# A change to a kernel

A Trainium2 kernel in Tile for eight cores. Each change is traced through the code before it is run; then its result is given, and at the end why.

## The inputs

From the reference program:

~~~python
D_MODEL = 1024
BATCH = 1
SEQ = 2048
DEPTH = 1
CHUNK = 64
Q_BLOCK = 128
EPS = 1e-6
MASK_VALUE = -1e30
MIN_FORGET = 1e-6
D_MIX = D_MODEL
S5_WIDTH = D_MIX // 4
DIFF_WIDTH = 3 * D_MIX // 8
HGRN_WIDTH = D_MIX - S5_WIDTH - DIFF_WIDTH
S5_GROUP = 16
S5_GROUPS = S5_WIDTH // S5_GROUP
S5_STATE = 64
S5_DT_MIN = 1e-3
S5_DT_MAX = 1e-1
DIFF_HEADS = 6
DIFF_VDIM = DIFF_WIDTH // DIFF_HEADS
DIFF_QKDIM = DIFF_VDIM // 2
HGRN_HEADS = 6
HGRN_DIM = HGRN_WIDTH // HGRN_HEADS
D_FF = 2816
CONV_WIDTH = 3
IN_SIZES = (S5_WIDTH,
            DIFF_WIDTH, DIFF_WIDTH, DIFF_WIDTH,
            HGRN_WIDTH, HGRN_WIDTH, HGRN_WIDTH, HGRN_WIDTH)
D_IN = sum(IN_SIZES)
kernel_name = "hybrid_s5_diffattn_hgrn2_convffn"
_first_inputs = setup_float32
_narrow_inputs = setup_float32
~~~

The reference program's inputs, by name, type and shape, before any split over the cores:

~~~text
x: bfloat16 [1, 2048, 1024]
norm_mix_g: bfloat16 [1, 1024]
w_in: bfloat16 [1, 1024, 2944]
s5_lambda_re: bfloat16 [1, 16, 64]
s5_lambda_im: bfloat16 [1, 16, 64]
s5_log_step: bfloat16 [1, 16]
s5_b_re: bfloat16 [1, 16, 64, 16]
s5_b_im: bfloat16 [1, 16, 64, 16]
s5_c_re: bfloat16 [1, 16, 16, 64]
s5_c_im: bfloat16 [1, 16, 16, 64]
s5_d: bfloat16 [1, 256]
s5_w_glu: bfloat16 [1, 256, 256]
diff_lambda_q1: bfloat16 [1, 32]
diff_lambda_k1: bfloat16 [1, 32]
diff_lambda_q2: bfloat16 [1, 32]
diff_lambda_k2: bfloat16 [1, 32]
diff_subln_g: bfloat16 [1, 64]
hgrn_lb_logits: bfloat16 [1, 384]
hgrn_norm_g: bfloat16 [1, 64]
w_out: bfloat16 [1, 1024, 1024]
norm_ffn_g: bfloat16 [1, 1024]
w_up: bfloat16 [1, 1024, 2816]
w_gate: bfloat16 [1, 1024, 2816]
conv_w: bfloat16 [1, 3, 2816]
conv_b: bfloat16 [1, 2816]
w_down: bfloat16 [1, 2816, 1024]
final_norm_g: bfloat16 [1024]
~~~

## The kernel

This version passes the check below. Parts that the changes do not touch are left out, as marked.

~~~python
import math
import ml_dtypes
import numpy as np
from concourse import mybir
import concourse.bass as bass
BF = mybir.dt.bfloat16
F32 = mybir.dt.float32
I32 = mybir.dt.int32
U16 = mybir.dt.uint16
ACT = mybir.ActivationFunctionType
ALU = mybir.AluOpType
AX = mybir.AxisListType
NC = 8
D = 1024
EPS = 1e-6
H = 6
C_U, C_Q, C_K, C_V = 0, 256, 640, 1024
C_HQ, C_HF, C_HI, C_HG = 1408, 1792, 2176, 2560
KW = H * 256
VW = H * 65
VX = 2 * VW + H
NT = 22
SLOPES = [2.0 ** (-8.0 * (i + 1) / H) for i in range(H)]
LEVELS = [64, 32, 16, 8]
def bf16(v):
    import struct
    u = struct.unpack("<I", struct.pack("<f", v))[0]
# ... lines 28 to 34 stand in the diff
    p = np.arange(128)
    rm = np.zeros((NC, 128, 512), np.float32)
    f32c = np.zeros((NC, 128, 16), np.float32)
    mk = np.zeros((NC, 128, H, 128), np.float32)
    qtab = np.zeros((NC, 1, KW), np.float32)
    for c in range(NC):
        q = p % 64
        i = 8 * q + c
        j = np.arange(512)
        R = np.maximum(j[None, :] - i[:, None], 0).astype(np.float64)
        R += np.where(j[None, :] >= 64 * (q[:, None] // 8) + 64, 1e30, 0.0)
        rm[c] = R
        iq = 8 * np.arange(16) + c
        dist = np.maximum(p[:, None] - iq[None, :], 0)
        vis = (p[:, None] < 64) | (np.arange(16)[None, :] >= 8)
# ... lines 50 to 55 stand in the diff
        f32c[c, :, 0:8] = (np.arange(8) < c)[None, :]
        f32c[c, :, 8:16] = 1.0 - f32c[c, :, 0:8]
    kaug = np.ones((6, NC, H, 256), np.float32)
    t = np.arange(256)
    for c in range(NC):
        jhi, jlo = 256 * c + 128 * (t // 128), t % 128
        for rr, v in enumerate((jhi, jlo, jhi, jlo)):
            kaug[rr, c] = v
    bfs = np.zeros((128, TBW + 768), np.float32)
    bfs[:, 0:128] = np.eye(128)
    t = np.arange(128)
    for li, hf in enumerate(LEVELS):
        m = (t[None, :] // hf == p[:, None] // hf + 1) & ((p[:, None] // hf) % 2 == 0)
        bfs[:, 128 + 128 * li:256 + 128 * li] = m
    bfs[:, 640:768] = M29 * ((t[None, :] // 8 == p[:, None] // 8) & (t[None, :] >= p[:, None]))
    z = np.zeros((H, 4, 32))
    for h in range(H):
# ... lines 73 to 76 left out
        for b in (32, 96):
            bfs[b:b + 2, 768 + h] = s1
            bfs[b + 2:b + 4, 768 + h] = s2
    bfs[:, ZO:ZO + 768] = z.reshape(1, -1)
    bfs[:, 1286:1292] = bfs[:, 768:774]
    bfs[[36, 100], 1286:1292] = 0.0
    for c in range(2):
        b = 64 * c
        bfs[b:b + 32, 774 + b:774 + b + 64] = 1.0
        bfs[b:b + 32, 902 + b + 36] = 1.0
# ... lines 87 to 92 stand in the diff
    ax = ("core_a", "core_b", "hbm")
    return {
        "s5_lambda_re": (None, ax, None),
        "s5_lambda_im": (None, ax, None),
        "s5_log_step": (None, ax),
        "s5_b_re": (None, ax, None, None),
        "s5_b_im": (None, ax, None, None),
        "s5_c_re": (None, ax, None, None),
        "s5_c_im": (None, ax, None, None),
    }
def kernel(tc, ins, outs):
    nc = tc.nc
    V, A, G, T, S = nc.vector, nc.scalar, nc.gpsimd, nc.tensor, nc.sync
    groups = [list(range(NC))]
# ... lines 107 to 112 left out
    with es:
        cst = es.enter_context(tc.sbuf_pool(name="cst", bufs=1))
        ps1 = es.enter_context(tc.psum_pool(name="ps1", bufs=2))
        ps2 = es.enter_context(tc.psum_pool(name="ps2", bufs=2))
        ps3 = es.enter_context(tc.psum_pool(name="ps3", bufs=2))
        mid = es.enter_context(tc.sbuf_pool(name="mid", bufs=1))
        sm = es.enter_context(tc.sbuf_pool(name="sm", bufs=2))
        def p1(name, shape, dt=F32):
            return ps1.tile(shape, dt, name=name, tag="p1")
        def p2(name, shape, dt=F32):
            return ps2.tile(shape, dt, name=name, tag="p2")
        def p3(name, shape, dt=F32):
            return ps3.tile(shape, dt, name=name, tag="p3")
# ... lines 126 to 142 left out
        atp = atx.enter_context(tc.sbuf_pool(name="atp", bufs=2, side="right"))
        pin = ExitStack()
        wip = pin.enter_context(tc.sbuf_pool(name="wip", bufs=1, side="right"))
        hgt = pin.enter_context(tc.sbuf_pool(name="hgt", bufs=1, side="right"))
        xs = wip.tile([128, 2, D], BF, name="xs", tag="xs")
        tbf = cst.tile([128, TBW], BF, name="tbf")
# ... lines 149 to 152 left out
        def wtile(src, pool=None, after=None):
            t = (pool or wst).tile([128, 8, 256], BF, name="w", tag="w")
            if after is not None:
                G.tensor_copy(t[:, 0, 0:2], after)
            S.dma_start(out=t[:], in_=src)
            return t
        wi = {}
        def load_wi(j):
            n = min(256, 2944 - 256 * j)
            t = wst.tile([128, 8, 256], BF, name="w", tag="w")
            S.dma_start(out=t[:, :, 0:n], in_=w_in[0, :, 256 * j:256 * j + n].rearrange("(k p) f -> p k f", p=128))
            wi[j] = t
        for g in range(2):
            (S if g == 0 else A).dma_start(out=xc[:, g], in_=x[0, bass.ds(pid * 256 + g * 128, 128), :])
        S.dma_start(out=tbf[:], in_=bfd[:, 0:TBW])
        A.dma_start(out=rows1[0:8, :], in_=ins["norm_mix_g"][0, :].rearrange("(a b) -> a b", b=128))
# ... lines 169 to 171 left out
        A.dma_start(out=xs[:], in_=xv[bass.ds(pid, 1), :, :].rearrange("o (g p) d -> p (o g) d", p=128))
        for j in (1, 7, 8, 6, 10, 11, 9, 0):
            load_wi(j)
        sK = wip.tile([128, KW], BF, name="sK")
        sV = wip.tile([128, VX], BF, name="sV")
# ... lines 177 to 180 left out
                (V if b == 32 else G).memset(kK[b:b + 32, r:r + 2].rearrange("p r f -> p (r f)").bitcast(F32), 0.0)
        for b in (32, 96):
            G.dma_start(out=kK[b:b + 6].rearrange("p r f -> p (r f)"), in_=kaugd[:, :])
        G.dma_start(out=tf32[:], in_=f32d[bass.ds(pid, 1), :, :].rearrange("o p f -> p (o f)"))
        ident = tbf[:, 0:128]
        hm = tbf[:, 128:768].rearrange("p (l t) -> p l t", t=128)
        E1 = tbf[:, 774:902]
        Eq = tbf[:, 902:1030]
# ... lines 189 to 194 stand in the diff
        mnot = tf32[:, 8:16]
        kvv = wip.tile([128, KN], F32, name="kvv")
        G.iota(kvv[:, 0:5], [[1, 5]], base=0, channel_multiplier=0, allow_small_or_imprecise_dtypes=True)
        G.iota(kvv[:, 5:69], [[4, 64]], base=4, channel_multiplier=0, allow_small_or_imprecise_dtypes=True)
        ABx = wip.tile([128, 2, 4, 32], BF, name="ABx")
        CAx = wip.tile([128, 2, 8, 32], BF, name="CAx")
        G.memset(ABx[:], 0.0)
        G.memset(CAx[:], 0.0)
        s5p = wip.tile([128, 3], BF, name="s5p")
# ... lines 204 to 207 left out
        braw = wip.tile([128, 2, 16], BF, name="braw")
        craw = wip.tile([32, 2, 64], BF, name="craw")
# ... lines 210 to 219 left out
        T.transpose(pt[:, 0:8], rows1[0:8, :], ident[0:8, 0:8])
# ... lines 221 to 225 left out
        def rms_scale(dst, ss, n, width):
            V.tensor_scalar(ss, ss, 1.0 / width, EPS, op0=ALU.mult, op1=ALU.add)
            G.tensor_tensor(dst, ss, mhalf[:, 0:n], op=ALU.pow)
        epsc = cst.tile([128, 1], F32, name="epsc")
        V.memset(epsc[:], EPS)
        def rms_act(dst, ss, width):
            A.activation(ss, ss, ACT.Ln, scale=1.0 / width, bias=epsc[:])
            A.activation(dst, ss, ACT.Exp, scale=-0.5)
        def norm_transpose(xt, gcol, dst, pool):
            ss = sm.tile([128, 2], F32, name="ss")
            rr = sm.tile([128, 2], F32, name="rr")
            for g in range(2):
                scr = p2("scr", [128, D])
                A.activation(scr[:], xt[:, g, :], ACT.Square, accum_out=ss[:, g:g + 1])
                rms_act(rr[:, g:g + 1], ss[:, g:g + 1], D)
            xnt = pool.tile([128, 2, D], BF, name="xnt", tag="xnt", bufs=1)
            for g in range(2):
                V.tensor_scalar(xnt[:, g, :], xt[:, g, :], rr[:, g:g + 1], None, op0=ALU.mult)
                tp = p1("tp", [128, 8, 128], BF)
                for k in range(8):
                    T.transpose(tp[:, k], xnt[:, g, k * 128:(k + 1) * 128], ident)
                V.tensor_tensor(dst(g), tp[:], gcol.unsqueeze(2).to_broadcast([128, 8, 128]), op=ALU.mult)
        hT = wip.tile([128, 8, 256], BF, name="hT")
        hsT = wip.tile([128, 8, 256], BF, name="hsT", tag="hsT")
        norm_transpose(xc, gmix, lambda g: hT[:, :, g * 128:(g + 1) * 128], wip)
        def proj_fm(col, src, n=256):
            j, o = col // 256, col % 256
            p = p1("pf", [128, 256])
            for k in range(8):
                T.matmul(p[:], lhsT=wi[j][:, k, o:o + 128], rhs=src[:, k, :], start=(k == 0), stop=(k == 7))
            return p
        def proj_tm(col, g, src, n=384):
            p = p1("ptm", [128, n])
            c0 = col
            while c0 < col + n:
                j, o = c0 // 256, c0 % 256
                m = min(256 - o, col + n - c0)
                for k in range(8):
                    T.matmul(p[:, c0 - col:c0 - col + m], lhsT=src[:, k, g * 128:(g + 1) * 128], rhs=wi[j][:, k, o:o + m],
# ... lines 265 to 267 left out
        for b in (32, 96):
            V.memset(sK[b:b + 32].bitcast(F32), 0.0)
        V.memset(sV[:, 0:2 * VW].rearrange("p (a e) -> p a e", e=65)[:, :, 64:65], 1.0)
        Qa = kvp.tile([128, H, 256], BF, name="Qa")
        for b in (32, 96):
            V.tensor_copy(Qa[b:b + 32], qs0[b:b + 32, :].unsqueeze(2).to_broadcast([32, H, 256]))
            A.dma_start(out=Qa[b + 5:b + 6].rearrange("p h t -> p (h t)"), in_=qtd[bass.ds(pid, 1), :, :].rearrange("o p f -> (o p) f"))
        for i in range(3):
            p = proj_fm(C_K + 128 * i, hT)
            for r in range(4):
                h, c = (4 * i + r) // 2, r % 2
                eng = V.tensor_copy if r < 2 else A.copy
                eng(sK[64 * c:64 * c + 32, h * 256:(h + 1) * 256], p[32 * r:32 * r + 32, :])
        for g in range(2):
            p = proj_tm(C_V, g, hT)
            V.tensor_copy(sV[:, g * VW:(g + 1) * VW].rearrange("p (h e) -> p h e", e=65)[:, :, 0:64],
                          p[:].rearrange("p (h e) -> p h e", e=64))
        sq = hgt.tile([128, KW], BF, name="sqk", tag="dl", bufs=2)
# ... lines 286 to 294 left out
        with tc.collective(replica_groups=groups, shared_outs=[kK[:], kV[:]], sems=1) as cc:
            (r_,) = cc.sems
            for c in range(2):
                cc.remote_dma_broadcast_einops(kK[64 * c:64 * c + 32], sK[64 * c:64 * c + 32], remote_sem=r_, repeat="R p f -> S p R f")
            cc.remote_dma_broadcast_einops(kV[:], sV[:], remote_sem=r_, repeat="R p f -> S p R f")
            cc.wait_inc(r_, 48, acquire=[kK[:], kV[:]])
        G.dma_start(out=rows1d[:], in_=ins["s5_d"][0, :].rearrange("(a b) -> a b", b=128))
        G.dma_start(out=rows2[0:8, :], in_=ins["norm_ffn_g"][0, :].rearrange("(a b) -> a b", b=128))
        G.dma_start(out=rows2[8:30, :], in_=ins["conv_b"][0, :].rearrange("(a b) -> a b", b=128))
        G.dma_start(out=rows2[30:96, :], in_=ins["conv_w"][0, :, :].rearrange("w (a b) -> (w a) b", b=128))
        for i, nm in enumerate(("diff_lambda_q1", "diff_lambda_k1", "diff_lambda_q2", "diff_lambda_k2")):
            G.dma_start(out=lamv[:, i], in_=ins[nm][0, :].partition_broadcast(128))
        G.dma_start(out=sublng[:], in_=ins["diff_subln_g"][0, :].partition_broadcast(128))
        G.dma_start(out=hnorm[:], in_=ins["hgrn_norm_g"][0, :].partition_broadcast(128))
# ... lines 309 to 326 left out
        def w1(name, shape, dt=F32):
            return wip.tile(shape, dt, name=name)
# ... lines 329 to 360 left out
        sq = hgt.tile([128, KW], BF, name="sqq", tag="dl", bufs=2)
        qn = wip.tile([128, KW], BF, name="qn", tag="xnt")
        A.activation(sq[:], Qa[:].rearrange("p h t -> p (h t)"), ACT.Square)
        tiny = cst.tile([128, 1], F32, name="tiny")
        V.memset(tiny[:], 1e-30)
        pk1 = p2("pk1", [128, 1024])
        pk2 = p2("pk2", [128, 512])
        for n in range(3):
            T.matmul(pk1[:, n * 512:(n + 1) * 512] if n < 2 else pk2[:], lhsT=Eq, rhs=sq[:, n * 512:(n + 1) * 512], start=True, stop=True)
        for n in range(3):
            qnf = hgt.tile([128, 512], F32, name="qnf", tag="dl", bufs=2)
            A.activation(qnf[:], pk1[:, n * 512:(n + 1) * 512] if n < 2 else pk2[:], ACT.Ln, bias=tiny[:])
            A.activation(qn[:, n * 512:(n + 1) * 512], qnf[:], ACT.Exp, scale=0.5)
        pw = w1("pw", [128, 2, 6])
        for a, b, o in ((0, 5, 0), (68, 69, 5)):
            tt(pw[:, :, o:o + b - a], ph[:, :, a:b], mg[:, a:b].unsqueeze(1).to_broadcast([128, 2, b - a]), ALU.mult)
# ... lines 377 to 382 left out
        tt(den, den, t1_, ALU.add)
        V.reciprocal(den, den)
        V.tensor_scalar(nre, pw[:, 0, 1:2], -1.0, None, op0=ALU.add)
        tt(cre, nre, lre, ALU.mult)
        tt(t1_, pw[:, 1, 1:2], lim, ALU.mult)
        tt(cre, cre, t1_, ALU.add)
# ... lines 389 to 391 left out
        tt(cim, cim, t1_, ALU.subtract)
        tt(cim, cim, den, ALU.mult)
        def cmul(ore, oim, are, aim, bre, bim, t):
            V.tensor_tensor(ore, are, bre, op=ALU.mult)
            V.tensor_tensor(t, aim, bim, op=ALU.mult)
            V.tensor_tensor(ore, ore, t, op=ALU.subtract)
            V.tensor_tensor(oim, are, bim, op=ALU.mult)
            V.tensor_tensor(t, aim, bre, op=ALU.mult)
            V.tensor_tensor(oim, oim, t, op=ALU.add)
        Bb = w1("Bb", [128, 2, 16])
        tb = w1("tb", [128, 16])
        cmul(Bb[:, 0], Bb[:, 1], cre.to_broadcast([128, 16]), cim.to_broadcast([128, 16]), braw[:, 0], braw[:, 1], tb[:])
        Cc = w1("Cc", [128, 2, 16])
        p = p2("ct", [64, 2, 32], BF)
        for i in range(2):
            T.transpose(p[:, i], craw[:, i], ident[0:32, 0:32])
# ... lines 408 to 412 left out
        for K_, O_, src_ in ((4, AB, Bb), (5, CA, Cc)):
            s4 = [128, K_, 16]
            cmul(O_[:, 0], O_[:, 1], pw[:, 0, 0:K_].unsqueeze(2).to_broadcast(s4), pw[:, 1, 0:K_].unsqueeze(2).to_broadcast(s4),
                 src_[:, 0].unsqueeze(1).to_broadcast(s4), src_[:, 1].unsqueeze(1).to_broadcast(s4), tc5[:, 0:K_])
        for e in range(2):
            pp = slice(64 * e, 64 * e + 64)
            cc_ = slice(16 * e, 16 * e + 16)
# ... lines 420 to 423 left out
        p = p2("wbt", [128, 2, 128], BF)
        for i in range(2):
            T.transpose(p[:, i], ABx[:, i].rearrange("p k c -> p (k c)"), ident)
        V.tensor_copy(s5s[:, 0:256], p[:].rearrange("p i n -> p (i n)"))
        p = p2("tpt", [128, 128])
# ... lines 429 to 433 left out
        with tc.collective(replica_groups=groups, shared_outs=[s5sa[:], s5ta[:]], sems=1) as cc:
            (r_,) = cc.sems
            cc.remote_dma_broadcast_einops(s5sa[:], s5s[:], remote_sem=r_, repeat="R p f -> S p R f")
            cc.remote_dma_broadcast_einops(s5ta[:], s5t[:], remote_sem=r_, repeat="R p f -> S p R f")
            cc.wait_inc(r_, 32, acquire=[s5sa[:], s5ta[:]])
        def maxpass(h, Rm, Qbd, Z):
            mx = sm.tile([128, 4], F32, name="mx")
            Cht = wip.tile([128, 1024], F32, name="Ch", tag="xs")
            Ch = Cht[:, 0:512]
            G.tensor_scalar(Ch, Rm[:, 0:512], -2.0 * SLOPES[h], None, op0=ALU.mult)
            mp = sm.tile([128, 4, 2], F32, name="mp")
            for u in (3, 2, 1, 0):
                for b0 in range(0, u + 1, 2):
                    nbk = min(2, u + 1 - b0)
# ... lines 448 to 454 stand in the diff
                        V.tensor_reduce(mp[:, u, 0:1] if b0 == 0 else mp[:, u, 1:2], p[:, 0:512 * npl], axis=AX.X, op=ALU.max)
                    if u == 3 and b0 == 2:
                        V.tensor_tensor(mp[:, u, 0:1], mp[:, u, 0:1], mp[:, u, 1:2], op=ALU.max)
                    if npl < nbk:
                        V.tensor_tensor_reduce(p[:, 512 * npl:512 * nbk], p[:, 512 * npl:512 * nbk], Ch, 1.0,
                                               -3e38 if u == 0 else mp[:, u, 0:1], op0=ALU.add, op1=ALU.max,
                                               accum_out=mx[:, u:u + 1])
            V.tensor_scalar(mx[:], mx[:], -1.0, None, op0=ALU.mult)
            V.tensor_copy(Z[:, h, :, 4], mx[:])
            V.tensor_tensor(Z[:, h, :, 5], mx[:], Z[:, h, :, 4], op=ALU.subtract)
            p = p2("ra", [128, 2, 512])
            for c in range(2):
                for u in range(4):
                    T.matmul(p[64 * c + 32:64 * c + 64, c, u * 64:(u + 1) * 64], lhsT=Z[64 * c:64 * c + 64, h, u],
                             rhs=ident[64 * c:64 * c + 64, 64 * c:64 * c + 64], start=True, stop=True)
            for c in range(2):
                b = 64 * c + 32
                V.tensor_copy(Qa[b:b + 32, h, :], p[b:b + 32, c, 0:256])
        kmx = sm.tile([128, H], F32, name="kmx")
        V.tensor_reduce(kmx[:], kV[:, :, KMC:KMC + H].rearrange("p r h -> p h r"), axis=AX.X, op=ALU.max)
        V.tensor_scalar(kmx[:], kmx[:], 0.25, None, op0=ALU.mult)
        half = cst.tile([128, H], F32, name="half")
        V.memset(half[:], 0.5)
        G.tensor_tensor(kmx[:], kmx[:], half[:], op=ALU.pow)
        pk = wip.tile([128, H, 256], BF, name="pk", tag="hsT")
        for r in range(NC):
            V.tensor_tensor(pk[:, :, 32 * r:32 * r + 32], Qa[:, :, 32 * r:32 * r + 32],
                            kK[:, r].rearrange("p (h a s) -> p h a s", h=H, s=8)[:, :, :, bass.ds(pid, 1)].rearrange("p h a o -> p h (a o)"), op=ALU.mult)
        uq = wip.tile([128, H, 256], BF, name="uq", tag="xs")
        V.tensor_tensor(uq[:], qn[:].rearrange("p (h t) -> p h t", h=H), kmx[:].unsqueeze(2).to_broadcast([128, H, 256]), op=ALU.mult)
        pkf = pk[:].rearrange("p h t -> p (h t)")
        uqf = uq[:].rearrange("p h t -> p (h t)")
        Qaf = Qa[:].rearrange("p h t -> p (h t)")
        pk1 = p2("pk1", [128, 1024])
        pk2 = p2("pk2", [128, 512])
        gp = sm.tile([128, 4], F32, name="gp")
# ... lines 491 to 494 left out
        for o_, a, b in ((pk1[:], 0, 1024), (pk2[:], 1024, 1536)):
            for c in range(2):
                q32 = slice(64 * c + 32, 64 * c + 64)
                V.scalar_tensor_tensor(Qaf[q32, a:b], uqf[q32, a:b], -1.0, o_[q32, :], op0=ALU.mult, op1=ALU.add)
            V.tensor_tensor_reduce(o_, uqf[:, a:b], o_, 1.0, 0.0, op0=ALU.add, op1=ALU.max,
                                   accum_out=gp[:, a // 1024:a // 1024 + 1])
        V.tensor_tensor(gp[:, 2:3], gp[:, 0:1], gp[:, 1:2], op=ALU.max)
        fl = sm.tile([128, 1], BF, name="fl")
        V.tensor_scalar(fl[:], gp[:, 2:3], 66.0, None, op0=ALU.is_gt)
        onec = cst.tile([128, 1], BF, name="onec")
        V.memset(onec[:], 1.0)
        pfl = p2("pfl", [1, 1])
        T.matmul(pfl[:], lhsT=fl[:], rhs=onec[:], start=True, stop=True)
        fli = sm.tile([1, 1], I32, name="fli")
        V.tensor_copy(fli[:], pfl[:])
        def kblk(c, h, j):
            return kK[64 * c:64 * c + 64, j // 2, h * 256 + (j % 2) * 128:h * 256 + (j % 2) * 128 + 128]
# ... lines 512 to 540 stand in the diff
            p = proj_fm(C_HF + 128 * i, hT)
            V.tensor_scalar(ff[:, i], p[:], -40.0, None, op0=ALU.max)
        A.activation(ff[:], ff[:], ACT.Exp, scale=-1.0)
        V.tensor_scalar(ff[:], ff[:], 999999.0, None, op0=ALU.min)
        lf = hgt.tile([128, 3, 256], F32, name="lf", tag="dl", bufs=2)
        A.activation(lf[:], ff[:], ACT.Ln, bias=1.0)
        fo = hgt.tile([128, 768], BF, name="fo", tag="el", bufs=2)
        A.activation(fo[:], lf[:].rearrange("p i t -> p (i t)"), ACT.Exp, scale=-1.0)
        G.tensor_tensor(kk[:].rearrange("p i t -> p (i t)"), ff[:].rearrange("p i t -> p (i t)"), fo[:], op=ALU.mult)
        bb = hgt.tile([128, 3, 256], F32, name="bb")
        ones = cst.tile([128, 1], F32, name="ones")
        V.memset(ones[:], 1.0)
        for i in range(3):
            V.tensor_tensor_scan(bb[:, i], ones[:].to_broadcast([128, 256]), lf[:, i], 0.0, op0=ALU.mult, op1=ALU.subtract)
        for i in range(3):
            p = proj_fm(C_HQ + 128 * i, hT)
            V.tensor_scalar(qq[:, i], p[:], -40.0, None, op0=ALU.max)
# ... lines 558 to 560 left out
        for src in (qq, sg):
            sf_ = src[:].rearrange("p a b -> p (a b)")
            e1 = hgt.tile([128, 768], BF, name="e1", tag="el", bufs=2)
            e2 = hgt.tile([128, 768], F32, name="e2", tag="dl", bufs=2)
            e3 = hgt.tile([128, 768], BF, name="e3", tag="el", bufs=2)
            A.activation(e1[:], sf_, ACT.Exp, scale=-1.0)
            A.activation(e2[:], e1[:], ACT.Ln, bias=1.0)
            A.activation(e3[:], e2[:], ACT.Exp, scale=-1.0)
            V.tensor_tensor(sf_, sf_, e3[:], op=ALU.mult)
        G.tensor_tensor(sg[:].rearrange("p g (h e) -> p (g h) e", e=64), sg[:].rearrange("p g (h e) -> p (g h) e", e=64),
                        hnorm[:].unsqueeze(1).to_broadcast([128, 12, 64]), op=ALU.mult)
# ... lines 572 to 578 left out
        STW = 3 * 64 + 3 + 16
        st = hgp.tile([128, STW], F32, name="st")
        sta = hgp.tile([128, NC, STW], F32, name="sta")
        A.activation(st[:, 192:195], bb[:, :, 255], ACT.Exp)
        bbf = bb[:].rearrange("p i t -> p (i t)")
        kkf = kk[:].rearrange("p i t -> p (i t)")
        qqf = qq[:].rearrange("p i t -> p (i t)")
# ... lines 586 to 589 left out
        def scores(lh, rh, li):
            for e in range(2):
                hp = slice(64 * e, 64 * e + 64)
                for i0, ni in ((0, 2), (2, 1)):
                    p = p1("hs", [128, 4, 128])
                    for i in range(i0, i0 + ni):
                        for g in range(2):
                            ts_ = slice(g * 128, (g + 1) * 128)
                            T.matmul(p[:, (i - i0) * 2 + g], lhsT=lh[hp, i, ts_], rhs=rh[hp, i, ts_], start=True, stop=True)
                    o_ = SM[:, e, i0:i0 + ni].rearrange("p i g t -> p (i g) t")
                    m_ = hm[:, li].unsqueeze(1).to_broadcast([128, 2 * ni, 128])
# ... lines 601 to 604 left out
        dl = hgt.tile([128, 768], F32, name="dl", tag="dl", bufs=2)
        bv = bbf.rearrange("p (n b) -> p n b", b=8)
        G.tensor_tensor(dl[:].rearrange("p (n b) -> p n b", b=8), bv, bv[:, :, 3:4].to_broadcast([128, 96, 8]), op=ALU.subtract)
        XD = hgt.tile([128, 3, 256], BF, name="XD", tag="X", bufs=2)
        XQ = hgt.tile([128, 3, 256], BF, name="XQ", tag="X", bufs=2)
        el = hgt.tile([128, 768], BF, name="el", tag="el", bufs=2)
        A.activation(el[:], dl[:], ACT.Exp, bias=m20[:])
        V.tensor_tensor(XQ[:].rearrange("p i t -> p (i t)"), el[:], qqf, op=ALU.mult)
        el = hgt.tile([128, 768], BF, name="el", tag="el", bufs=2)
        A.activation(el[:], dl[:], ACT.Exp, scale=-1.0)
# ... lines 615 to 617 left out
        el = hgt.tile([128, 768], BF, name="el", tag="el", bufs=2)
        A.activation(el[:], bbf, ACT.Exp)
        V.tensor_tensor(qe[:].rearrange("p i t -> p (i t)"), el[:], qqf, op=ALU.mult)
        ke = hgt.tile([128, 3, 256], BF, name="ke", tag="X", bufs=2)
        el = hgt.tile([128, 768], BF, name="el", tag="el", bufs=2)
        for i in range(3):
            A.activation(el[:, i * 256:(i + 1) * 256], bb[:, i], ACT.Exp, scale=-1.0, bias=bb[:, i, 255:256])
        V.tensor_tensor(ke[:].rearrange("p i t -> p (i t)"), el[:], kkf, op=ALU.mult)
        keT = hgt.tile([128, 2, 384], BF, name="keT", tag="el", bufs=2)
        for g in range(2):
            p = p1("ket", [128, 384], BF)
            for i in range(3):
                T.transpose(p[:, i * 128:(i + 1) * 128], ke[:, i, g * 128:(g + 1) * 128], ident)
# ... lines 631 to 666 left out
        with tc.collective(replica_groups=groups, shared_outs=[sta[:]], sems=1) as cc:
            (r_,) = cc.sems
            cc.remote_dma_broadcast_einops(sta[:], st[:], remote_sem=r_, repeat="R p f -> S p R f")
            cc.wait_inc(r_, 16, acquire=[sta[:]])
        for li, hf in enumerate([128] + LEVELS):
# ... lines 672 to 675 left out
            X = hgt.tile([128, 3, 256], BF, name="X", tag="X", bufs=2)
# ... lines 677 to 707 left out
        S.dma_start(out=wglu[:], in_=ins["s5_w_glu"][0].rearrange("(k p) f -> p k f", p=128))
        def wff_src(i):
            nm = ("w_up", "w_gate")[i % 2]
            return ins[nm][0, :, (i // 2) * 256:(i // 2 + 1) * 256].rearrange("(k p) f -> p k f", p=128)
        wfs = [wtile(wff_src(i)) for i in range(5)]
        post = hgs.enter_context(tc.sbuf_pool(name="hgo", bufs=1))
        sub8 = cst.tile([128, 64], F32, name="sub8")
        V.tensor_scalar(sub8[:], sublng[:], 0.8, None, op0=ALU.mult)
        mixT = atp.tile([128, 8, 256], BF, name="mixT", bufs=1)
        lam = cst.tile([128, 8], F32, name="lam")
# ... lines 718 to 743 left out
        def hgrn_out(sbd):
            Yc = post.tile([128, 2, 384], F32, name="Yc", tag="D")
            for i in range(3):
                for g in range(2):
                    p = pa("ho", [128, 128])
                    T.matmul(p[:], lhsT=qe[:, i, g * 128:(g + 1) * 128], rhs=sbd[:, i], start=True, stop=False)
                    for e in range(2):
                        vs = slice(i * 128 + e * 64, i * 128 + e * 64 + 64)
# ... lines 752 to 754 left out
                    A.copy(Yc[:, g, i * 128:(i + 1) * 128], p[:])
            sqc = post.tile([128, 2, 384], F32, name="sqc", tag="B")
            ssx = post.tile([128, 12], F32, name="ssx")
            rrx = post.tile([128, 12], F32, name="rrx")
            V.tensor_tensor(sqc[:], Yc[:], Yc[:], op=ALU.mult)
            V.tensor_reduce(ssx[:], sqc[:].rearrange("p g (h e) -> p (g h) e", e=64), axis=AX.X, op=ALU.add)
            rms_act(rrx[:], ssx[:], 64)
            V.tensor_tensor(Yc[:].rearrange("p g (h e) -> p (g h) e", e=64), Yc[:].rearrange("p g (h e) -> p (g h) e", e=64),
                            rrx[:].unsqueeze(2).to_broadcast([128, 12, 64]), op=ALU.mult)
# ... lines 764 to 766 left out
        def hgrn_fin(ycb):
            for g in range(2):
                p = p1("yct", [128, 3, 128], BF)
                for i in range(3):
                    T.transpose(p[:, i], ycb[:, g, i * 128:(i + 1) * 128], ident)
                A.copy(mixT[:, 5:8, g * 128:(g + 1) * 128], p[:])
        def s5_carry(stm):
# ... lines 774 to 777 left out
            mlr = mless.unsqueeze(2).to_broadcast([128, 8, 8])
            are, aim = (s5ta[:, :, 129 + i].unsqueeze(1).to_broadcast([128, 8, 8]) for i in range(2))
            G.tensor_tensor(M[:, :, 0, 0], are, mlr, op=ALU.mult)
            G.tensor_tensor(M[:, :, 0, 0], M[:, :, 0, 0], mnot.unsqueeze(2).to_broadcast([128, 8, 8]), op=ALU.add)
# ... lines 782 to 785 left out
            for r in range(1, NC - 1):
                V.tensor_tensor(xn2[:], M[:, r], xin[:].unsqueeze(2).to_broadcast([128, 2, 2, 8]), op=ALU.mult)
                V.tensor_tensor(xin[:], xn2[:, 0], xn2[:, 1], op=ALU.add)
                V.tensor_tensor(xin[:], xin[:], stm[:, r].rearrange("p (i q) -> p i q", i=2), op=ALU.add)
# ... lines 790 to 792 left out
            for i in range(2):
                V.tensor_tensor(xt8[:], s5ta[:, :, 128], xin[:, i], op=ALU.mult)
                V.tensor_tensor(zin[:, i, :, 0], zin[:, i, :, 0], xt8[:], op=ALU.add)
                V.tensor_tensor_scan(zz[:, i].rearrange("p q j -> p (q j)"), r4[:].rearrange("p q j -> p (q j)"),
                                     zin[:, i].rearrange("p q j -> p (q j)"), 0.0, op0=ALU.mult, op1=ALU.add)
# ... lines 798 to 802 left out
            V.tensor_tensor(XP[:, 0, :, 1:64], zin[:, 0, :, 0:63], zt[:, 0, :, 0:63], op=ALU.subtract)
            V.tensor_tensor(XP[:, 1, :, 1:64], zin[:, 1, :, 0:63], zt[:, 1, :, 0:63], op=ALU.add)
            return XP, zt
        def sigm(o, a):
            A.activation(o, a, ACT.Exp, scale=-1.0)
            A.activation(o, o, ACT.Ln, bias=1.0)
            A.activation(o, o, ACT.Exp, scale=-1.0)
        def s5_out(XP, zt):
# ... lines 811 to 822 left out
            for f in range(2):
                V.scalar_tensor_tensor(ysf[:, f], uT[:, f], pc1[:, 8 + f:9 + f], py[:, f], op0=ALU.mult, op1=ALU.add)
            y2 = post.tile([128, 2, 256], F32, name="y2")
            A.activation(y2[:], ysf, ACT.Square)
            V.tensor_scalar(y2[:], y2[:], 0.0713548162726, 1.59576912161, op0=ALU.mult, op1=ALU.add)
# ... lines 828 to 830 left out
            V.tensor_tensor(zg[:], y2[:], ysf, op=ALU.mult)
            return zg
        def s5_fin(zg):
            for m in range(2):
                p = p1("glu", [128, 256])
                for k in range(2):
                    T.matmul(p[:], lhsT=wglu[:, k, m * 128:(m + 1) * 128], rhs=zg[:, k], start=(k == 0), stop=(k == 1))
                t = sm.tile([128, 256], F32, name="tg")
# ... lines 839 to 849 stand in the diff
            if h == 2:
                ycb_ = hgrn_out(sbd_)
            if h == 3:
                hgrn_fin(ycb_)
                zg_ = s5_out(*xp_)
            if h == 4:
                s5_fin(zg_)
                hgs.close()
                xmp = es.enter_context(tc.sbuf_pool(name="xmp", bufs=1))
                gfin = xmp.tile([128, D], BF, name="gfin")
# ... lines 860 to 938 stand in the diff
            for n in range(2):
                for k in (0, 1, 5, 6, 7, 2, 3, 4):
                    T.matmul(p[:, n * 512:(n + 1) * 512], lhsT=mixT[:, k, g * 128:(g + 1) * 128],
                             rhs=wof[k // 2][:, k % 2, n * 512:(n + 1) * 512], start=(k == 0), stop=(k == 4))
            V.tensor_tensor(xm[:, g], p[:], xc[:, g], op=ALU.add)
        atx.close()
        ph1.close()
# ... lines 946 to 952 left out
        with tc.collective(replica_groups=groups, shared_outs=[halo[:, 1:9, :]], sems=1) as cc:
            (r_,) = cc.sems
            cc.remote_dma_broadcast_einops(halo[:, 1:9, :], hs_[:], remote_sem=r_, repeat="R p f -> S p R f")
            cc.wait_inc(r_, 16, acquire=[halo[:, 1:9, :]])
        V.tensor_copy(h2[:, :, 0:2], halo[:, bass.ds(pid, 1), :].rearrange("p o (k t) -> p (o k) t", t=2))
        act = fin.tile([128, NT, 256], BF, name="act")
        wfs += [wtile(wff_src(i), wsb, after=halo[:, 1, 0:2]) for i in range(9, 17)]
        wfs += [wtile(wff_src(i), after=halo[:, 1, 0:2]) for i in range(17, 22)]
        wds = []
        for q in range(11):
            t = fin.tile([128, 2, D], BF, name="wd", tag="wd", bufs=11)
            G.tensor_copy(t[:, 0, 0:2], halo[:, 1, 0:2])
            S.dma_start(out=t[:], in_=ins["w_down"][0, q * 256:(q + 1) * 256, :].rearrange("(k p) f -> p k f", p=128))
            wds.append(t)
        cb = pc2[:, 8:30]
        cw = [pc2[:, 30 + 22 * w:52 + 22 * w] for w in range(3)]
        for t in range(NT):
            wup, wgt = wfs[2 * (t // 2)], wfs[2 * (t // 2) + 1]
            cs = slice((t % 2) * 128, (t % 2) * 128 + 128)
            if t % 2 == 0:
                pug = p2("pug", [128, 2, 512])
                pu = pug[:, 0, 0:258]
                pg = pug[:, 1, 0:256]
            else:
                pu = p1("pu", [128, 258])[:]
                pg = p3("pg", [128, 256])[:]
# ... lines 979 to 984 left out
            V.scalar_tensor_tensor(u2[:], pu[:, 1:257], cw[1][:, t:t + 1], u2[:], op0=ALU.mult, op1=ALU.add)
            V.scalar_tensor_tensor(u2[:], pu[:, 0:256], cw[0][:, t:t + 1], u2[:], op0=ALU.mult, op1=ALU.add)
# ... lines 987 to 992 left out
        for g in range(2):
            p = p2("dn", [128, D])
# ... lines 995 to 998 left out
            V.tensor_tensor(xm[:, g], p[:], xm[:, g], op=ALU.add)
            ss = sm.tile([128, 1], F32, name="ssf")
            rr = sm.tile([128, 1], F32, name="rrf")
            scr = p2("scr", [128, D])
            A.activation(scr[:], xm[:, g], ACT.Square, accum_out=ss[:])
            rms_scale(rr[:], ss[:], 1, D)
            of = fin.tile([128, D], BF, name="of", bufs=2)
            V.scalar_tensor_tensor(of[:], xm[:, g], rr[:], gfin[:], op0=ALU.mult, op1=ALU.mult)
            with tc.collective(replica_groups=groups, shared_outs=[oall[:, g]], sems=1) as cc:
                (r_,) = cc.sems
                cc.remote_dma_broadcast_einops(oall[:, g], of[:], remote_sem=r_, repeat="R p f -> S p R f")
                cc.wait_inc(r_, 16, acquire=[oall[:, g]])
            S.dma_start(out=out[0, :, :].rearrange("(r g p) f -> g p r f", g=2, p=128)[g], in_=oall[:, g])
~~~

## The check

Each version is built for the chip and then run in the instruction-level simulator with its race detector on. The run must end, and the outputs must be finite and agree with the reference within bounds. A version can fail by a data race, a semaphore race, a deadlock, NaN or inf, wrong values, a read of memory that it has not written, or a refusal by the build. The simulator fills memory that was never written with NaN and refuses most reads of bytes that still belong to an earlier tile. Tile gives a tile its slot at its first write; tiles of one tag take their slots in the order in which the code first writes them, while other ready work may be reordered; a deadlock over slots is found when the kernel is built.

## Change 1, to the kernel above

~~~diff
--- before.py
+++ after.py
@@ -28,7 +28,7 @@
     u = (u + 0x7FFF + ((u >> 16) & 1)) & 0xFFFF0000
     return struct.unpack("<f", struct.pack("<I", u))[0]
 M29 = 2.0 ** 29
-TBW = 2060 - 768
+TBW = 2060 - 768 + 64
 ZO = TBW
 KMC = 2 * VW
 def core_tables():
@@ -50,6 +50,7 @@
         for h in range(H):
             m = -2.0 * SLOPES[h] * dist + np.where(vis, 0.0, -1e30)
             mk[c, 0:16, h] = mk[c, 64:80, h] = m.T
+            mk[c, 16, h] = mk[c, 80, h] = -1e30
         il = 8 * np.arange(256) + c
         for h in range(H):
             qtab[c, 0, h * 256:(h + 1) * 256] = [bf16(-SLOPES[h] * v) for v in il]
@@ -87,6 +88,10 @@
         bfs[b:b + 32, 1030 + b + 36] = -0.5
         for rr in range(32, 38):
             bfs[b + rr, 1158 + b + rr] = 1.0
+    for b in (0, 64):
+        bfs[b:b + 16, 1292:1308] = np.eye(16)
+        bfs[b + 16, 1324:1340] = 1.0
+        bfs[b:b + 16, 1340:1356] = np.eye(16)
     bt = ml_dtypes.bfloat16
     return rm, f32c, kaug.astype(bt).reshape(6, NC * H * 256), bfs.astype(bt), qtab.astype(bt), mk.astype(bt)
 def input_shard_spec():
@@ -189,6 +194,7 @@
         Es = tbf[:, 1030:1158]
         Ia = tbf[:, 1158:1286]
         qs0 = tbf[:, 1286:1292]
+        pat = tbf[:, 1292:1356].rearrange("p (a q) -> p a q", a=2)
         Mk = cst.tile([128, H, 128], BF, name="Mk")
         G.dma_start(out=Mk[:], in_=mkd[bass.ds(pid, 1), :, :, :].rearrange("o p h f -> p (o h) f"))
         mless = tf32[:, 0:8]
@@ -448,7 +454,7 @@
                     p = p2("sm", [128, 1024])
                     for bi in range(nbk):
                         r = b0 + bi
-                        T.matmul(p[:, bi * 512:(bi + 1) * 512].rearrange("p (r t) -> p r t", r=2), lhsT=Qbd[:, h, u],
+                        T.matmul(p[:, bi * 512:(bi + 1) * 512].rearrange("p (r t) -> p r t", r=2), lhsT=Qbd[:, h % 3, u],
                                  rhs=kK[:, 2 * r:2 * r + 2, h * 256:(h + 1) * 256], start=True, stop=True)
                     npl = nbk - 1 if b0 + nbk == u + 1 else nbk
                     if npl > 0:
@@ -512,29 +518,32 @@
         def vblk(h, j):
             o = (j % 2) * VW + h * 65
             return kV[:, j // 2, o:o + 65]
+        PDs = [atp.tile([128, 2, 2, 8, 128], BF, name="PD%d" % i, bufs=1) for i in range(2)]
+        for t in PDs:
+            for c in range(2):
+                G.memset(t[:, c].rearrange("p d j q -> p (d j q)").bitcast(F32), 0.0)
         unsafe = nc.values_load(fli[0:1, 0:1], min_val=0, max_val=128)
         with tc.If(unsafe > 0):
             if True:
                 Rm = wip.tile([128, 1024], F32, name="Rm", tag="hsT")
                 S.dma_start(out=Rm[:, 0:512], in_=rmd[bass.ds(pid, 1), :, :].rearrange("o p f -> p (o f)"))
-                PT0 = atp.tile([128, 2, 9, 256], BF, name="PT")
-                PT1 = atp.tile([128, 2, 9, 256], BF, name="PT")
-                Zt = PT0[:].rearrange("p c r l -> p (c r l)")[:, 0:768]
+                Zt = atp.tile([128, 768], BF, name="Zt", tag="PF")[:]
                 S.dma_start(out=Zt, in_=bfd[:, ZO:ZO + 768])
                 Z = Zt.rearrange("p (h u m) -> p h u m", h=H, u=4)
-                Qbd = PT1[:].rearrange("p c r l -> p (c r l)")[:, 0:H * 512].rearrange("p (h u m) -> p h u m", h=H, u=4)
-                G.memset(Qbd, 0.0)
-                for c in range(2):
-                    V.tensor_copy(Qbd[64 * c:64 * c + 64, :, :, 64 * c:64 * c + 64],
-                                  Qa[64 * c:64 * c + 64].rearrange("p h (u q) -> p h u q", u=4))
-                    b = 64 * c + 32
-                    V.tensor_copy(Qbd[b:b + 32, :, :, 64 * c:64 * c + 64],
-                                  qs0[b:b + 32, :].unsqueeze(2).unsqueeze(3).to_broadcast([32, H, 4, 64]))
+                Qb = [(atp, wip)[i].tile([128, 3, 4, 128], BF, name="Qb%d" % i, tag=("PF", "xnt")[i]) for i in range(2)]
+                for i in range(2):
+                    G.memset(Qb[i][:], 0.0)
+                    for c in range(2):
+                        V.tensor_copy(Qb[i][64 * c:64 * c + 64, :, :, 64 * c:64 * c + 64],
+                                      Qa[64 * c:64 * c + 64, 3 * i:3 * i + 3].rearrange("p h (u q) -> p h u q", u=4))
+                        b = 64 * c + 32
+                        V.tensor_copy(Qb[i][b:b + 32, :, :, 64 * c:64 * c + 64],
+                                      qs0[b:b + 32, 3 * i:3 * i + 3].unsqueeze(2).unsqueeze(3).to_broadcast([32, 3, 4, 64]))
                 for h in range(H):
-                    maxpass(h, Rm, Qbd, Z)
+                    maxpass(h, Rm, Qb[h // 3], Z)
         ff = hgt.tile([128, 3, 256], F32, name="ff", tag="dl", bufs=2)
-        kk = hgt.tile([128, 3, 256], BF, name="kk")
-        qq = hgt.tile([128, 3, 256], BF, name="qq")
+        kk = wip.tile([128, 3, 256], BF, name="kk", tag="sV")
+        qq = wip.tile([128, 3, 256], BF, name="qq", tag="sK")
         vv = hgp.tile([128, 2, 384], BF, name="vv")
         sg = hgp.tile([128, 2, 384], BF, name="sg")
         for i in range(3):
@@ -839,11 +848,74 @@
                 V.tensor_scalar(t[:], p[:], -40.0, None, op0=ALU.max)
                 sigm(t[:], t[:])
                 V.tensor_tensor(mixT[:, m], t[:], zg[:, m], op=ALU.mult)
-        idd = [ident[64 * c:64 * c + 64, 64 * c:64 * c + 16].unsqueeze(1) for c in range(2)]
-        for h in range(H):
+        pend = []
+        def pop():
+            if pend:
+                pend.pop(0)()
+        Yats = {}
+        def pv(h, PF, PD, po, c):
+            for g in range(2):
+                for j in range(8 * g + 8):
+                    if j < 8 * g:
+                        w = PF[:, c, j]
+                    else:
+                        w = PD[:, c, g, j - 8 * g]
+                    T.matmul(po[:, g * 2 + c, 0:65], lhsT=w, rhs=vblk(h, j),
+                             start=(c == 0 and g == 0 and j == 0), stop=(c == 1 and g == 1 and j == 15))
+        def head_out(h, po):
             e_ = h % 2
             if e_ == 0:
-                Yat = atp.tile([128, 2, 128], F32, name="Yat")
+                Yats[h // 2] = atp.tile([128, 2, 128], F32, name="Yat")
+            Yat = Yats[h // 2]
+            rs = sm.tile([128, 4], F32, name="rs")
+            t1 = sm.tile([128, 2, 64], F32, name="t1")
+            pov = po[:].rearrange("p (g c) e -> p g c e", c=2)
+            V.reciprocal(rs[:], po[:, :, 64])
+            V.tensor_scalar(rs[:, 1:4:2], rs[:, 1:4:2], lam[:, 4:5], None, op0=ALU.mult)
+            ya = Yat[:, :, e_ * 64:(e_ + 1) * 64]
+            V.tensor_tensor(ya, pov[:, :, 0, 0:64], rs[:, 0:3:2].unsqueeze(2).to_broadcast([128, 2, 64]), op=ALU.mult)
+            V.tensor_tensor(t1[:], pov[:, :, 1, 0:64], rs[:, 1:4:2].unsqueeze(2).to_broadcast([128, 2, 64]), op=ALU.mult)
+            V.tensor_tensor(ya, ya, t1[:], op=ALU.subtract)
+            if e_ == 1:
+                kt = h // 2
+                sq = atp.tile([128, 2, 128], F32, name="sqa", bufs=1)
+                ssx = sm.tile([128, 4], F32, name="ssa")
+                rrx = sm.tile([128, 4], F32, name="rra")
+                V.tensor_tensor(sq[:], Yat[:], Yat[:], op=ALU.mult)
+                V.tensor_reduce(ssx[:], sq[:].rearrange("p g (h e) -> p (g h) e", e=64), axis=AX.X, op=ALU.add)
+                rms_act(rrx[:], ssx[:], 64)
+                yb = atp.tile([128, 2, 128], BF, name="yb")
+                for g in range(2):
+                    for e in range(2):
+                        V.scalar_tensor_tensor(yb[:, g, e * 64:e * 64 + 64], Yat[:, g, e * 64:e * 64 + 64],
+                                               rrx[:, 2 * g + e:2 * g + e + 1], sub8[:], op0=ALU.mult, op1=ALU.mult)
+                return yb
+        yRs = {}
+        def pair_send(kt, yb):
+            p = p3("ybt", [128, 2, 128], BF)
+            for g in range(2):
+                T.transpose(p[:, g], yb[:, g], ident)
+            yS = atp.tile([128, 8, 32], BF, name="yS")
+            yR = atp.tile([128, 8, 32], BF, name="yR")
+            V.tensor_copy(yS[:].rearrange("p s a -> p (s a)"), p[:].rearrange("p g t -> p (g t)"))
+            with tc.collective(replica_groups=groups, shared_outs=[yR[:]], sems=1) as cc:
+                (r_,) = cc.sems
+                cc.remote_dma_broadcast_einops(yR[:], yS[:], remote_sem=r_, rearrange="R P S F -> S P R F")
+                cc.wait_inc(r_, 16, acquire=[yR[:]])
+            yRs[kt] = yR
+        def pair_recv(kt):
+            V.tensor_copy(mixT[:, 2 + kt].rearrange("p (a r) -> p r a", r=8), yRs[kt][:])
+        def finish_head(h, po):
+            yb = head_out(h, po)
+            if yb is not None and h < H - 1:
+                pend.append(lambda: None)
+                pend.append(lambda: pair_send(h // 2, yb))
+                pend.extend([lambda: None] * 3)
+                pend.append(lambda: pair_recv(h // 2))
+            elif yb is not None:
+                pair_send(h // 2, yb)
+                pair_recv(h // 2)
+        for h in range(H):
             if h == 1:
                 sbd_, stm_ = hgrn_carry()
                 xp_ = s5_carry(stm_)
@@ -860,79 +932,54 @@
                 G.dma_start(out=gfin[:], in_=ins["final_norm_g"][:].partition_broadcast(128))
                 wsx = ExitStack()
                 wsb = wsx.enter_context(tc.sbuf_pool(name="wsb", bufs=12, reuse_waits="tile"))
-            PT = atp.tile([128, 2, 9, 256], BF, name="PT")
-            for r0 in (0, 4):
-                pc_ = [p2("st", [128, 1024]) for c in range(2)]
+            PF = atp.tile([128, 2, 8, 128], BF, name="PF")
+            PD = PDs[h % 2]
+            def tri(dst, a, first=True, last=True):
+                for d in range(2):
+                    for u in range(2):
+                        for c in range(2):
+                            cp = slice(64 * c, 64 * c + 64)
+                            T.matmul(dst[c][:, 2 * d + u], lhsT=kblk(c, h, 8 * d + 2 * a + u),
+                                     rhs=Qa[cp, h, 128 * d + 32 * a:128 * d + 128],
+                                     start=(first and d == 0 and u == 0), stop=False)
+                for d in range(2):
+                    for c in range(2):
+                        cp = slice(64 * c, 64 * c + 64)
+                        T.matmul(dst[c][:, 2 * d:2 * d + 2, 0:32], lhsT=Mk[cp, h], rhs=pat[cp], start=False, stop=(last and d == 1))
+            pf = [p2("st", [128, 8, 128]) for c in range(2)]
+            for j in range(8):
                 for c in range(2):
-                    cp = slice(64 * c, 64 * c + 64)
-                    for rb in (r0, r0 + 2):
-                        for r in (rb, rb + 1):
-                            o = (r - r0) * 256
-                            T.matmul(pc_[c][:, o + 16 * r:o + 256], lhsT=kblk(c, h, r), rhs=Qa[cp, h, 16 * r:256], start=(r == rb), stop=False)
-                            if r > 0:
-                                T.matmul(pc_[c][:, o:o + 16 * r], lhsT=kblk(c, h, 16 - r), rhs=Qa[cp, h, 256 - 16 * r:256],
-                                         start=False, stop=False)
-                        o = (rb - r0) * 256
-                        dB = pc_[c][:, o:o + 512].rearrange("p (r l) -> p r l", l=256)[:, (1 if rb == 0 else 0):2, 0:16]
-                        T.matmul(dB, lhsT=Mk[cp, h], rhs=idd[c].to_broadcast([64, 1 if rb == 0 else 2, 16]), start=False, stop=False)
-                        dA = pc_[c][:, o + 16 * rb:o + 16 * rb + 32].rearrange("p (r e) -> p r e", e=16)
-                        dA = bass.AP(dA.tensor, dA.offset, [list(dA.ap[0]), [272, 2], [1, 16]])
-                        T.matmul(dA, lhsT=Mk[cp, h], rhs=idd[c].to_broadcast([64, 2, 16]), start=False, stop=True)
+                    T.matmul(pf[c][:, j], lhsT=kblk(c, h, j), rhs=Qa[64 * c:64 * c + 64, h, 128:256],
+                             start=(j % 4 == 0), stop=(j % 4 == 3))
+            for c in range(2):
+                A.activation(PF[:, c], pf[c][:], ACT.Exp)
+            pop()
+            p = p2("st", [128, 2, 4, 128])
+            tri([p[:, c] for c in range(2)], 0)
+            A.activation(PD[:, :, :, 0:2].rearrange("p c d j q -> p (c d) (j q)"),
+                         p[:].rearrange("p c (d u) q -> p (c d) (u q)", u=2), ACT.Exp)
+            pop()
+            p = p2("st", [128, 2, 512])
+            tri([p[:, c, 0:384].rearrange("p (b q) -> p b q", q=96) for c in range(2)], 1)
+            for c in range(2):
+                A.activation(PD[:, c, :, 2:4, 32:128], p[:, c, 0:384].rearrange("p (d u q) -> p d u q", d=2, u=2), ACT.Exp)
+            pop()
+            p = p2("st", [128, 2, 512])
+            pzs = [[p[:, c, o:o + 4 * w].rearrange("p (b q) -> p b q", b=4) for c in range(2)] for w, o in ((64, 0), (32, 256))]
+            for a_ in (2, 3):
+                tri(pzs[a_ - 2], a_, first=(a_ == 2), last=(a_ == 3))
+            for a_ in (2, 3):
                 for c in range(2):
-                    A.activation(PT[:, c, r0:r0 + 4, :].rearrange("p r l -> p (r l)"), pc_[c][:], ACT.Exp)
-            pl = p2("sl", [128, 2, 512])
-            for c in range(2):
-                T.matmul(pl[:, c, 0:128], lhsT=kblk(c, h, 8), rhs=Qa[64 * c:64 * c + 64, h, 128:256], start=True, stop=False)
-                T.matmul(pl[:, c, 0:16], lhsT=Mk[64 * c:64 * c + 64, h], rhs=ident[64 * c:64 * c + 64, 64 * c:64 * c + 16], start=False, stop=True)
-            A.activation(PT[:, :, 8, 128:256], pl[:, :, 0:128], ACT.Exp)
-            po = p3("po", [65, 2, 256])
-            for c in range(2):
-                for j in range(16):
-                    if j <= 8:
-                        src = PT[:, c, j, 16 * j:256]
-                    else:
-                        src = PT[:, c, 16 - j, 0:256 - 16 * j]
-                    T.matmul(po[:, c, 16 * j:256], lhsT=vblk(h, j), rhs=src, start=(j == 0), stop=(j == 15))
-            oT = atp.tile([65, 2, 256], BF, name="oT")
-            A.copy(oT[:], po[:])
-            pt_ = p3("otp", [128, 4, 66], BF)
-            for g in range(2):
-                for c in range(2):
-                    T.transpose(pt_[:, g * 2 + c, 0:65], oT[:, c, g * 128:(g + 1) * 128], ident[0:65, 0:65])
-            rs = sm.tile([128, 4], F32, name="rs")
-            V.reciprocal(rs[:], pt_[:, :, 64])
-            for g in range(2):
-                V.tensor_scalar(rs[:, 2 * g + 1:2 * g + 2], rs[:, 2 * g + 1:2 * g + 2], lam[:, 4:5], None, op0=ALU.mult)
-                t1 = sm.tile([128, 64], F32, name="t1")
-                V.tensor_scalar(t1[:], pt_[:, 2 * g + 1, 0:64], rs[:, 2 * g + 1:2 * g + 2], None, op0=ALU.mult)
-                V.scalar_tensor_tensor(Yat[:, g, e_ * 64:(e_ + 1) * 64], pt_[:, 2 * g, 0:64], rs[:, 2 * g:2 * g + 1], t1[:],
-                                       op0=ALU.mult, op1=ALU.subtract)
-            if e_ == 1:
-                kt = h // 2
-                sq = atp.tile([128, 2, 128], F32, name="sqa", bufs=1)
-                ssx = sm.tile([128, 4], F32, name="ssa")
-                rrx = sm.tile([128, 4], F32, name="rra")
-                V.tensor_tensor(sq[:], Yat[:], Yat[:], op=ALU.mult)
-                V.tensor_reduce(ssx[:], sq[:].rearrange("p g (h e) -> p (g h) e", e=64), axis=AX.X, op=ALU.add)
-                rms_act(rrx[:], ssx[:], 64)
-                yb = atp.tile([128, 2, 128], BF, name="yb")
-                for g in range(2):
-                    for e in range(2):
-                        V.scalar_tensor_tensor(yb[:, g, e * 64:e * 64 + 64], Yat[:, g, e * 64:e * 64 + 64],
-                                               rrx[:, 2 * g + e:2 * g + e + 1], sub8[:], op0=ALU.mult, op1=ALU.mult)
-                p = p3("ybt", [128, 2, 128], BF)
-                for g in range(2):
-                    T.transpose(p[:, g], yb[:, g], ident)
-                yS = atp.tile([128, 8, 32], BF, name="yS")
-                yR = atp.tile([128, 8, 32], BF, name="yR")
-                V.tensor_copy(yS[:].rearrange("p s a -> p (s a)"), p[:].rearrange("p g t -> p (g t)"))
-                with tc.collective(replica_groups=groups, shared_outs=[yR[:]], sems=1) as cc:
-                    (r_,) = cc.sems
-                    cc.remote_dma_broadcast_einops(yR[:], yS[:], remote_sem=r_, rearrange="R P S F -> S P R F")
-                    cc.wait_inc(r_, 16, acquire=[yR[:]])
-                V.tensor_copy(mixT[:, 2 + kt].rearrange("p (a r) -> p r a", r=8), yR[:])
-                if kt == 2:
-                    wfs += [wtile(wff_src(i), wsb, after=yR[:, 0, 0:2]) for i in range(5, 9)]
+                    A.activation(PD[:, c, :, 2 * a_:2 * a_ + 2, 32 * a_:128],
+                                 pzs[a_ - 2][c].rearrange("p (d u) q -> p d u q", d=2), ACT.Exp)
+            pop()
+            po = p3("po", [128, 4, 66])
+            pend.insert(0, lambda h=h, PF=PF, PD=PD, po=po: pv(h, PF, PD, po, 0))
+            pend.insert(1, lambda h=h, PF=PF, PD=PD, po=po: (pv(h, PF, PD, po, 1), finish_head(h, po)))
+            if h == H - 1:
+                while pend:
+                    pop()
+        wfs += [wtile(wff_src(i), wsb, after=yRs[2][:, 0, 0:2]) for i in range(5, 9)]
         xm = xmp.tile([128, 2, D], F32, name="xm")
         for g in range(2):
             p = p2("op", [128, D])
~~~

### Trace

1. The hunks in order.
   - `TBW` grows by 64, so `ZO` moves from 1292 to 1356.
   - `mk` rows 16 and 80 get -1e30.
   - `bfs[:, 1292:1356]` gets two identities and a ones row per half.
   - `pat` is a [128, 2, 32] view of `tbf`.
   - `maxpass` indexes `Qbd[:, h % 3, u]`.
   - `PD0`, `PD1` (atp) are zeroed. `Zt` and `Qb0` use atp tag "PF", and `Qb1` uses wip tag "xnt".
   - `kk`, `qq` move from hgt to wip tags "sV", "sK".
   - The head loop is rewritten: tiles `PF`/`PD`, PSUM tags p2 and p3, deferred closures in `pend`, and the `yS`/`yR` collective split into send and receive.
   - The `wfs` 5 to 8 loads move after the loop.

2. Tables. Old columns end at 1292 (`qs0` is 1286:1292). Do the new ones collide with `z`? `bfs[:, ZO:ZO + 768]` now starts at 1356 and the array is `TBW + 768` = 2124 wide, so 1292:1356 is free. `tbf` is [128, TBW] and is loaded by `bfd[:, 0:TBW]`, so `pat` is written before its reads. The declaration of `bfd` is left out; nothing printed fixes its width otherwise.

3. The mask. Query l stands at 8l + core, so key block j starts at l = 16j. For block 8d+2a+u the columns begin at 128d+32a. With u=0, the first 16 columns need the diagonal mask and the next 16 none: `bfs[b:b + 16, 1292:1308] = np.eye(16)`, then zeros. With u=1, the first 16 must be hidden and the next 16 need the diagonal: row b+16 selects `mk` row 16 (-1e30), then 1340:1356 is the identity. Row 16+64 = 80 serves c=1. Values stay finite, and -1e30 times 0 is 0, so no NaN arises.

4. The `pf` matmuls. Each tile is 8×128 fp32, 4096 B, two banks. j=0 and j=4 start a bank, j=3 and j=7 stop it; j=1..3 meet cleared bits and overwrite. c=0 reads rows 0-63 and c=1 rows 64-127, so two row tiles run. Could they meet in one bank? The Trainium skill's PSUM page makes that a collision. `pf[c]` gives each c its own tile, hence its own banks.

5. `tri`, same question. a=0: `p[:, c]` is 4×128×4 = 2048 B, exactly bank c. a=1: columns 0:384 of bank c. a=2 and 3: 0:256 and 256:384 of bank c. No bank receives both row tiles. Start fires once per bank (`first and d == 0 and u == 0`, with `first=(a_ == 2)` for the shared tile). The a=3 matmuls then write untouched columns whose bits are clear. The mask matmul adds onto columns 0:32 of blocks 2d and 2d+1, whose bits were set by the score matmuls. Stop fires at the last d. Per the PSUM page this yields scores plus mask.

6. Exponentials.
   - a=0 fills PD j=0,1 over all 128 queries; c stride 2048 and d stride 1024 merge in PD, 512 and 256 in `p`.
   - a=1 fills j=2,3 over 32:128 (384 = 2·2·96).
   - a=2 fills 4:6 over 64:128; a=3 fills 6:8 over 96:128.
   
   Who writes PD j=6, q 0:96, which `pv` reads as a full 128-wide `lhsT`? The `G.memset` over `t[:, c]` for both c, and no head writes there later, so those remain zero, the right weight for hidden keys. PD0 and PD1 need separate slots: `w1` holds many live tiles in a bufs=1 pool through `name` alone, so the name is the tag.

7. `pv`. Output `po[:, g * 2 + c, 0:65]` is [128, 65] with K=128, one row tile. `po` is 1056 B, one bank. The only start is c=0, g=0, j=0; the other three column groups find clear bits and overwrite first. g=0 takes j 0..7 all from PD; g=1 takes 0..7 from PF (queries 128:256) and 8..15 from PD[1]. Column 65 is never written; is it read? `head_out` reads `0:64` and `64` only.

8. `head_out`. Slot order is g0c0, g0c1, g1c0, g1c1. `rs[:, 1:4:2]` picks 1 and 3 (c=1) for lambda, `0:3:2` picks 0 and 2. Each tensor_tensor has one PSUM input and one SBUF broadcast, which the PSUM page permits. `yb` follows the old formula.

9. The queue by hand, four pops per head.
   - h=0: nothing.
   - h=1: pv0 c0, pv0 c1 with `head_out(0)`.
   - h=2: pv1 c0; pv1 c1, which appends [n, send0, n, n, n, recv0]; n; send0. Two pv closures then go in front.
   - h=3: pv2, pv2, n, n; left [n, recv0].
   - h=4: pv3 c0; pv3 c1, which appends [n, send1, n, n, n, recv1]; n; recv0.
   - h=5: pv4, pv4, n, send1. The drain runs pv5, pv5 with send2 and recv2, n, n, n, recv1.
   
   Every send and receive runs before `mixT` is read by the output projection. `yRs[2]` exists before the `wfs` line. Pop closures bind h, PF, PD, po as defaults, and `finish_head` has its own h and yb, so late binding does no harm.

10. Slots. PF has two: PF_h is last read in head h+1's second pop and PF_{h+2} is written afterwards. PD alternates the same way. `po` takes its slot at pv c0 and is drained at the next pop, with no other p3 tile first written between them; send's `ybt` comes later. p2: `pf[0]` and `pf[1]` take both slots, the next "st" waits on one ACT read, which waits on `pf` matmuls and on the slot of PF_h. No cycle. yR2 needs yR0's slot, and recv0 precedes it in h=4. Yat 2 needs Yat 0, done in h=2.

11. The unsafe branch. Zt (1536 B) and Qb0 (3072 B) occupy the two PF slots of 4096 B; both are finished with before head 0. Qb1 (3072 B) takes "xnt" after `qn`, whose last printed read is the `uq` product. Both Qb copies read Qa before `maxpass` rewrites it. `Qb[h // 3]` with `h % 3` matches `3 * i:3 * i + 3`.

12. `kk` in "sV": 1536 B against VX = 786 elements, 1572 B. `qq` 1536 B against 3072 B. `sK` and `sV` were sources of the first collective. Does the new write wait for the outgoing read? The slot passes only after all accessors of the old tile, the broadcasts among them. wip and hgt are both entered on `pin`, so both are meant to live until that stack closes; the close itself is in lines left out.

13. Space. atp loses 2×9216 + 2×1024 = 20480 B and gains 2×4096 + 2×8192 = 24576 B, so +4096. hgt gives back 3072, tbf adds 128, sm's `t1` adds 512. The net is +1664 B while hgt lives, about 4.7 KB afterwards. The total cannot be formed from the printed lines; this stays the open risk.

14. Pool closing at h=4. The `hgs.close()` comes while pv3 and recv0 are pending. They touch PF, PD, po, kV, sm, Yat, sqa, yb, lam, sub8, epsc, yR and mixT, in atp, kvp, ps3, sm and cst, and use nothing from `post`. `idd`, `PT` and `oT` have no remaining printed reader.

15. Weighing. No printed line yields a fault. The riskiest new access is `pv` reading PD's never-exponentiated triangle, closed by the `G.memset` of both PDs before the loop. Next is the two-row-tile PSUM use, closed by one bank per c. The residual doubts are the unsummed space and the left-out lines. The forecast is a pass.

Verdict before the run: it passes the check (chance of passing: 80 in 100).

### Result

The version passed the check.

## Why change 1 passed

A near version deadlocked:

~~~text
concourse.bass_interp.DeadlockException: Deadlock detected!
Tile Ch_653 (needed by I-654, InstTensorScalarPtr from kernel.py::449) is waiting for a slot of tag 'xs' of pool 'wip' (bufs=1); all of that tag's slots are held by Qb0_640.
Tile sm_673 (needed by I-674, InstMatmult from kernel.py::457) is waiting for a slot of tag 'p2' of pool 'ps2' (bufs=2); all of that tag's slots are held by sm_660, sm_670.
If the tiles on a line above must be live at the same time, raise bufs= for their tag or give some of them another tag.
Core 0, ins I-665, InstCustomDveAnt from kernel.py::465 deadlocked waiting for instruction I-654, InstTensorScalarPtr from kernel.py::449 to complete in instruction I-665
[cut]
~~~

From that version to this one (the hunks that bear on the fault; one other is left out):

~~~diff
--- before.py
+++ after.py
@@ -528,8 +528,8 @@
                 Rm = wip.tile([128, 1024], F32, name="Rm", tag="hsT")
                 S.dma_start(out=Rm[:, 0:512], in_=rmd[bass.ds(pid, 1), :, :].rearrange("o p f -> p (o f)"))
-                Zt = atp.tile([128, 2, 8, 128], BF, name="PF")[:].rearrange("p c j q -> p (c j q)")[:, 0:768]
+                Zt = atp.tile([128, 768], BF, name="Zt", tag="PF")[:]
                 S.dma_start(out=Zt, in_=bfd[:, ZO:ZO + 768])
                 Z = Zt.rearrange("p (h u m) -> p h u m", h=H, u=4)
-                Qb = [wip.tile([128, 3, 4, 128], BF, name="Qb%d" % i, tag=("xs", "xnt")[i]) for i in range(2)]
+                Qb = [(atp, wip)[i].tile([128, 3, 4, 128], BF, name="Qb%d" % i, tag=("PF", "xnt")[i]) for i in range(2)]
                 for i in range(2):
                     G.memset(Qb[i][:], 0.0)
~~~

The place that could most easily have broken is slot tags in the unsafe branch. `maxpass` first writes `Cht`, tag "xs" of `wip` (bufs=1), once per h, and then reads `Qbd[:, h % 3, u]` in its matmuls. So a `Qb` tile read by `maxpass` must not hold "xs".

The line that keeps this right is `Qb = [(atp, wip)[i].tile(... tag=("PF", "xnt")[i]) ...]`. `Qb0` shares atp's "PF" with `Zt`: two tiles for the tag's two slots. `Qb1` takes "xnt", which nothing in `maxpass` requests.

The near version had `tag=("xs", "xnt")[i]`. `Qb0` then held the only "xs" slot until its last reader, in the h=2 call, while the first call already needed "xs" for `Ch`. The message says so: `Ch_653` waits for "xs", held by `Qb0_640`; `sm_673` waits for "p2", held by `sm_660` and `sm_670`; and I-665 waits on I-654, which writes `Ch`. The later matmuls that would release `Qb0` thus stand behind `Ch`.

The rule comes from the message: a tag's slot passes on only when its holder is released.

The other hunk between the two versions is not printed here. The message lines shown do not need it, since the tag of `Qb0` explains them.

On a chip. No chip run of this version is shown, and a pass in the simulator leaves that open.

The trace in hindsight. The forecast was right, but the deciding place was barely checked. Step 11 covers the unsafe branch's "PF" and "xnt" slots and sizes (1536, 3072 and 4096 B recount correctly). It never asks which tags `maxpass` itself requests, so `Ch` on "xs" goes unmentioned; step 10's "No cycle" covers the head loop only.

Step 13 recounts correctly. `t1` goes from 64 to 128 fp32, 256 B more per slot and 512 B over two slots; `oT` is the "2×1024" that leaves atp; and 4096 − 3072 + 128 + 512 = 1664.

Step 8 is false in one detail: not each tensor_tensor of `head_out` has a PSUM input. The two products with `rs` do, but `V.tensor_tensor(ya, ya, t1[:], op=ALU.subtract)` and the square of `Yat` read SBUF alone. The rule of at most one PSUM input still holds for all of them.

The pass settles space and `bfd`'s width, both resting on left-out lines.

To carry over. When a tile kept alive across repeated calls of a helper is put on a shared tag, list every tag the helper itself allocates and check that none with a full set of slots is held by a tile the helper still has to read.
